# A change to a kernel

A Trainium2 kernel in Tile for eight cores. Each change is traced through the code before it is run; then its result is given, and at the end why.

## The inputs

From the reference program:

~~~python
D_MODEL = 1024
BATCH = 1
SEQ = 256
DEPTH = 2
N_HEADS = 16
HEAD_DIM = D_MODEL // N_HEADS
MOBA_BLOCK = 256
MOBA_TOPK = 3
Q_CHUNK = 32
ROPE_THETA = 10000.0
RWKV_HEAD = 64
RWKV_HEADS = D_MODEL // RWKV_HEAD
DECAY_LORA = 64
AAA_LORA = 64
GATE_LORA = 128
LNX_EPS = 64e-5
D_FF = ((8 * D_MODEL // 3 + 127) // 128) * 128
CONV_WIDTH = 3
N_MIXERS = 2
N_ATTN_LAYERS = (DEPTH + N_MIXERS - 1) // N_MIXERS
N_RWKV_LAYERS = DEPTH // N_MIXERS
RMS_EPS = 1e-6
kernel_name = 'moba_rwkv7_convffn_hybrid'
_first_inputs = setup_float32
_narrow_inputs = setup_float32
~~~

The reference program's inputs, by name, type and shape, before any split over the cores:

~~~text
x: bfloat16 [1, 256, 1024]
norm_mix: bfloat16 [2, 1024]
norm_ffn: bfloat16 [2, 1024]
norm_final: bfloat16 [1024]
attn_w_qkv: bfloat16 [1, 1024, 3072]
attn_w_o: bfloat16 [1, 1024, 1024]
rwkv_mu: bfloat16 [1, 6, 1024]
rwkv_w_rkv: bfloat16 [1, 3, 1024, 1024]
rwkv_w0: bfloat16 [1, 1024]
rwkv_w1: bfloat16 [1, 1024, 64]
rwkv_w2: bfloat16 [1, 64, 1024]
rwkv_a0: bfloat16 [1, 1024]
rwkv_a1: bfloat16 [1, 1024, 64]
rwkv_a2: bfloat16 [1, 64, 1024]
rwkv_g1: bfloat16 [1, 1024, 128]
rwkv_g2: bfloat16 [1, 128, 1024]
rwkv_k_k: bfloat16 [1, 1024]
rwkv_k_a: bfloat16 [1, 1024]
rwkv_r_k: bfloat16 [1, 16, 64]
rwkv_lnx_w: bfloat16 [1, 1024]
rwkv_lnx_b: bfloat16 [1, 1024]
rwkv_w_o: bfloat16 [1, 1024, 1024]
ffn_w_gate: bfloat16 [2, 1024, 2816]
ffn_w_up: bfloat16 [2, 1024, 2816]
ffn_conv_w: bfloat16 [2, 3, 2816]
ffn_conv_b: bfloat16 [2, 2816]
ffn_w_down: bfloat16 [2, 2816, 1024]
~~~

## The kernel

This version passes the check below. Lines that stand in the diff are not repeated here, as marked.

~~~python
# ... lines 1 to 4 stand in the diff
import concourse.bass as bass
from concourse import mybir
BF = mybir.dt.bfloat16
F32 = mybir.dt.float32
HF = mybir.dt.float16
I32 = mybir.dt.int32
ALU = mybir.AluOpType
ACTF = mybir.ActivationFunctionType
AX = mybir.AxisListType
CORES = ("core_a", "core_b", "hbm")
S, D, FL = 256, 1024, 352
KT = 8
MT = ((0, 128), (128, 128), (256, 96))
HS = 64.0
KAPPA = math.exp(-0.5)
def input_shard_spec():
    return {
        "attn_w_o": (None, None, CORES),
        "rwkv_w_rkv": (None, None, None, CORES),
        "rwkv_w0": (None, CORES),
        "rwkv_w2": (None, None, CORES),
        "rwkv_a0": (None, CORES),
        "rwkv_a2": (None, None, CORES),
        "rwkv_g2": (None, None, CORES),
        "rwkv_k_k": (None, CORES),
        "rwkv_k_a": (None, CORES),
        "rwkv_r_k": (None, CORES, None),
        "rwkv_lnx_w": (None, CORES),
        "rwkv_lnx_b": (None, CORES),
        "rwkv_w_o": (None, None, CORES),
        "ffn_w_gate": (None, None, CORES),
        "ffn_w_up": (None, None, CORES),
        "ffn_conv_w": (None, None, CORES),
        "ffn_conv_b": (None, CORES),
        "ffn_w_down": (None, None, CORES),
    }
def _constants():
    p = np.arange(128)
    d = p % 64
# ... lines 44 to 56 stand in the diff
    causal = np.where(j > i, np.float32(-1e30), np.float32(0.0))
    same64 = (i // 64) == (j // 64)
    j64, i64 = p[:, None] % 64, np.arange(64)[None, :]
    same16 = (j64 // 16) == (i64 // 16)
    e64 = (j64 == i64).astype(np.float32)
    cols = [
        eye, z, eye,
        z, causal,
        np.ones((128, 128), np.float32),
        np.full((128, 128), 1.0 / D, np.float32),
        same64.astype(np.float32),
        np.concatenate([(j64 < i64) & same16, (i64 < j64) & same16], axis=1).astype(np.float32),
        np.concatenate([(i64 < j64) & ~same16, e64 - 1.0 / 64], axis=1).astype(np.float32),
        np.concatenate([j64 < i64, j64 <= i64], axis=1).astype(np.float32),
        np.concatenate([e64, e64], axis=1),
    ]
    names = ["eye", "z", "eye2", "z2", "causal", "ones", "onesd", "same64", "ul16", "locen", "mk", "eye64r"]
    return np.concatenate(cols, axis=1).astype(ml_dtypes.bfloat16), names, rope, eye
def kernel(tc, ins, outs):
    nc = tc.nc
    out = outs[0]
    V, A, G, T = nc.vector, nc.scalar, nc.gpsimd, nc.tensor
    cb_np, cnames, rope_np, eye_np = _constants()
    with tc.sbuf_pool(name="w", bufs=1) as W, tc.psum_pool(name="ps", bufs=8) as PS:
        _body(tc, nc, ins, out, W, PS, V, A, G, T, cb_np, cnames, rope_np, eye_np)
def _body(tc, nc, ins, out, W, PS, V, A, G, T, cb_np, cnames, rope_np, eye_np):
    stack = contextlib.ExitStack()
    pools = [W]
    def phase(name):
        stack.close()
        pools[0] = stack.enter_context(tc.sbuf_pool(name=name, bufs=1, reuse_waits="tile"))
    def sb(name, shape, dt=BF, tag=None):
        return pools[0].tile(list(shape), dt, name=name, tag=tag or name)
    def wsb(name, shape, dt=BF, tag=None):
        return W.tile(list(shape), dt, name=name, tag=tag or name)
    def ps(name, dt=F32):
        return PS.tile([128, 512 if dt == F32 else 1024], dt, name=name, tag="ps")
    def mm(o, l, r, start=True, stop=True):
        return T.matmul(o, l, r, start=start, stop=stop)
    def act(o, i, f=ACTF.Copy, **k):
        return A.activation(o, i, f, **k)
    groups = [list(range(8))]
    pid = nc.sync.partition_id()
# ... lines 100 to 112 stand in the diff
    C2["mk"] = C2["mk"].rearrange("p (a t) -> p a t", a=2)
    C["u16"], C["l16"] = C["ul16"][:, 0:64], C["ul16"][:, 64:128]
    C["lo16"], C["cen"] = C["locen"][:, 0:64], C["locen"][:, 64:128]
    C["uin"], C["eye64"] = C["mk"][:, 64:128], C["eye64r"][:, 0:64]
    wqkv = sb("wqkv", [128, 3, KT, 128])
    for n in range(3):
# ... lines 119 to 177 stand in the diff
    e_act = [[wsb(f"e_act{l}_{m}", [128, 8, S], HF) for m in range(3)] for l in range(2)]
    e_z = wsb("e_z", [128, 8, S], HF)
    e_fin = wsb("e_fin", [128, 2, 8, 65], F32)
# ... lines 181 to 186 stand in the diff
            cc.wait_inc(s, inc, acquire=[dst])
        def ag(dst, src):
            send(dst, src, "R p f -> S p R f")
        cst = wsb("cst", [128, 4], F32)
        V.memset(cst[:, 0:1], 1e-6)
        V.memset(cst[:, 1:2], 64e-5)
        V.memset(cst[:, 2:3], 10.0 * math.log(2.0))
        V.memset(cst[:, 3:4], math.log(HS))
        def rsqrt(o, i, eps, scale=1.0, post=None):
            act(o, i, ACTF.Ln, scale=scale, bias=cst[:, eps:eps + 1])
            if post is None:
                act(o, o, ACTF.Exp, scale=-0.5)
# ... lines 199 to 208 stand in the diff
        rs = sb("rs", [128, 2], F32)
        junk = sb("junk", [128, D])
        xh = sb("xh", [128, 2, D], HF)
        xT = sb("xT", [128, KT, S], HF)
        for i in range(2):
            act(junk[:], x_sb[:, i, :], ACTF.Square, accum_out=ss[:, i:i + 1])
            rsqrt(rs[:, i:i + 1], ss[:, i:i + 1], 0, scale=1.0 / D)
            V.tensor_scalar(out=xh[:, i, :], in0=x_sb[:, i, :], scalar1=rs[:, i:i + 1], scalar2=None, op0=ALU.mult)
            t0 = ps(f"xt{i}", HF)
            for k in range(KT):
# ... lines 219 to 247 stand in the diff
            pv = ps(f"pv{i}")
            for k in range(KT):
                mm(pv[:, 0:128], xT[:, k, i * 128:(i + 1) * 128], wqkv[:, 2, k, :], k == 0, k == KT - 1)
            act(vv[:, i, :], pv[:, 0:128])
        nmx = sb("nmx", [128, 4], F32)
        sm = sb("sm", [128, 4], F32)
        rsm = sb("rsm", [128, 4], F32)
        pt0 = ps("pt0", HF)
        pt1 = ps("pt1", HF)
        pr = {}
        for i in range(2):
            w = 128 * (i + 1)
            for h in range(2):
                hp = slice(64 * h, 64 * h + 64)
                n = 2 * i + h
                sc = ps(f"sc{n}")
                mm(sc[:, 0:w], eye, cbt[:, 4 - i:5, :].rearrange("p a b -> p (a b)"), True, False)
                mm(sc[:, 0:w], qr[hp, 0, i * 128:(i + 1) * 128], qr[hp, 1, 0:w], False, True)
                V.tensor_reduce(out=nmx[:, n:n + 1], in_=sc[:, 0:w], axis=AX.X, op=ALU.max, negate=True)
                pr[n] = sb(f"pr{n}", [128, w], HF)
                act(pr[n][:], sc[:, 0:w], ACTF.Exp, bias=nmx[:, n:n + 1], accum_out=sm[:, n:n + 1])
                V.reciprocal(rsm[:, n:n + 1], sm[:, n:n + 1])
                V.tensor_scalar(out=pr[n][:], in0=pr[n][:], scalar1=rsm[:, n:n + 1], scalar2=None, op0=ALU.mult)
                T.transpose(pt0[:, h * 256 + i * 128:h * 256 + (i + 1) * 128], pr[n][:, 0:128], eyeh[:])
                if i == 1:
                    T.transpose(pt1[:, h * 128:(h + 1) * 128], pr[n][:, 128:256], eyeh[:])
        pT0 = sb("pT0", [128, 2, S], HF)
        pT1 = sb("pT1", [128, 2, 128], HF)
        V.tensor_copy(pT0[:].rearrange("p a b -> p (a b)"), pt0[:, 0:512])
        act(pT1[:].rearrange("p a b -> p (a b)"), pt1[:, 0:256])
        po = ps("po")
        for h in range(2):
            hp = slice(64 * h, 64 * h + 64)
            mm(po[hp, 0:S], vv[:, 0, hp], pT0[:, h, :], True, False)
            mm(po[hp, 128:S], vv[:, 1, hp], pT1[:, h, :], False, True)
# ... lines 283 to 301 stand in the diff
            r = wsb(f"rstd{k}", [128, S], F32)
            rsqrt(r[:], prs[:, 0:S], 0, post=cst[:, 3:4])
            return r
        gsel = wsb("gsel", [128, 3], F32)
        ph = ps("ph0")
# ... lines 307 to 335 stand in the diff
                return gs
            def conv(m, gs):
                o, w = MT[m]
                pc = ps(f"pc{l}{m}")
# ... lines 340 to 346 stand in the diff
                o, w = MT[m]
                pu[m] = ps(f"pu{l}{m}")
                for k in range(KT):
                    mm(pu[m][0:w, 0:S], wu[l][:, k, o:o + w], hall[:, k, :], k == 0, k == KT - 1)
            def fin(m):
                o, w = MT[m]
                ab = wsb(f"ab{l}{m}", [128, S], HF, tag=f"ab{m}")
                V.tensor_tensor(out=ab[0:w, :], in0=pu[m][0:w, 0:S], in1=sl[m][0:w, :], op=ALU.mult)
                ag(e_act[l][m][0:w, :, :], ab[0:w, :])
            gs0 = gate(0)
            up(0)
            conv(0, gs0)
            fin(0)
            gs1 = gate(1)
            gs2 = gate(2)
            conv(1, gs1)
            up(1)
            fin(1)
            conv(2, gs2)
# ... lines 366 to 378 stand in the diff
        wA = wall
        wB = wsb("wB", [128, KT, 640])
        for k in range(KT):
            for (c, n, mu) in ((0, 64, 1), (64, 64, 4), (128, 128, 2), (256, 128, 0), (384, 128, 3), (512, 128, 5)):
                V.tensor_scalar(out=wB[:, k, c:c + n], in0=wall[:, k, c:c + n],
                                scalar1=col("mu", 8 * mu + k), scalar2=None, op0=ALU.mult)
            V.tensor_tensor(out=wA[:, k, :], in0=wall[:, k, :], in1=wB[:, k, :], op=ALU.subtract)
        hv = wsb("hv", [128, 4], F32)
        V.tensor_scalar(out=hv[:, 0:1], in0=col("rwkv_w0"), scalar1=0.5, scalar2=None, op0=ALU.mult)
        V.tensor_scalar(out=hv[:, 1:2], in0=col("rwkv_a0"), scalar1=0.5, scalar2=None, op0=ALU.mult)
        V.tensor_scalar(out=hv[:, 2:3], in0=col("rwkv_k_a"), scalar1=0.5, scalar2=None, op0=ALU.mult)
        V.tensor_scalar(out=hv[:, 3:4], in0=col("rwkv_k_a"), scalar1=-0.5, scalar2=1.0, op0=ALU.mult, op1=ALU.add)
        HP = (slice(0, 64), slice(64, 128))
        NC4 = range(4)
        def ch(ap):
            return ap.rearrange("p (c t) -> p c t", c=4)
        def bc4(m):
            return m.unsqueeze(1).to_broadcast([128, 4, 64])
        cs = sb("cs", [128, S + 1], F32)
        V.memset(cs[:, 0:1], 0.0)
        xn = sb("xn", [128, KT, S + 1], HF)
        V.memset(xn[:, :, 0:1], 0.0)
        r1 = rstd(1)
        A.preload_act_table_set("exp_and_others")
# ... lines 403 to 426 stand in the diff
        V.tensor_scalar(out=xh2, in0=nw[:, 3, :], scalar1=-0.5, scalar2=None, op0=ALU.mult)
        V.tensor_scalar(out=tt_.bitcast(I32), in0=nw[:, 3, :].bitcast(I32), scalar1=0, scalar2=1,
                        op0=ALU.bitwise_not, op1=ALU.arith_shift_right)
        V.tensor_scalar(out=yy.bitcast(I32), in0=tt_.bitcast(I32), scalar1=float(0x5F3759DF), scalar2=None, op0=ALU.add)
        for _ in range(3):
            V.tensor_tensor(out=tt_, in0=yy, in1=yy, op=ALU.mult)
            V.tensor_tensor(out=tt_, in0=tt_, in1=xh2, op=ALU.mult)
            V.scalar_tensor_tensor(out=yy, in0=tt_, scalar=1.5, in1=yy, op0=ALU.add, op1=ALU.mult)
# ... lines 435 to 443 stand in the diff
        V.tensor_tensor_scan(out=cs[:, 1:S + 1], data0=onesf[:], data1=th[:, 0, :], initial=0.0, op0=ALU.add, op1=ALU.add)
        csm = sb("csm", [128, 4, 65], F32)
        mid = cs[:, 32:S:64].unsqueeze(2)
        V.tensor_tensor(out=csm[:, :, 0:64], in0=ch(cs[:, 0:S]), in1=mid.to_broadcast([128, 4, 64]), op=ALU.subtract)
        V.tensor_tensor(out=csm[:, :, 64:65], in0=cs[:, 64:S + 1:64].unsqueeze(2), in1=mid, op=ALU.subtract)
        dc = sb("dc", [128, 3], F32)
        V.tensor_tensor(out=dc[:], in0=cs[:, 96:S:64], in1=cs[:, 32:192:64], op=ALU.subtract)
        ee = sb("ee", [128, 4, 65], F32)
        ei = sb("ei", [128, 4, 64], F32)
        act(ee[:], csm[:], ACTF.Exp, scale=-0.5 * KAPPA)
        act(ei[:], csm[:, :, 1:65], ACTF.Exp, scale=0.5 * KAPPA)
        fst = sb("fst", [128, 3], F32)
# ... lines 456 to 461 stand in the diff
        V.tensor_tensor(out=kk[:], in0=prn[:, 0:S], in1=kk[:], op=ALU.mult)
        AR = sb("AR", [128, 4, 2, 64])
        V.scalar_tensor_tensor(out=AR[:, :, 0, :], in0=ch(kk[:]), scalar=-1.0, in1=ee[:, :, 0:64], op0=ALU.mult, op1=ALU.mult)
        bt = sb("bt", [128, 4, 64])
# ... lines 466 to 472 stand in the diff
        kt = sb("kt", [128, 4, 64])
# ... lines 474 to 480 stand in the diff
        glb = sb("glb", [128, S], HF)
        G.tensor_scalar(out=glb[:], in0=gl[:], scalar1=0.5, scalar2=0.5, op0=ALU.mult, op1=ALU.add)
        pv = proj("pv_", 384)
        vT = sb("vT", [128, S], HF)
        act(vT[:], pv)
        def bmm(o, L, R, start=True, stop=True, cs_=NC4):
            for c in cs_:
                for h in HP:
                    mm(o(h, c), L[h, c, :], R[h, c, :], start is True or (start == 0 and c == cs_[0]),
                       stop is True or (stop == 0 and c == cs_[-1]))
        def bank(name):
            p = ps(name)
            return p, (lambda h, c: p[h, 64 * c:64 * c + 64])
        def pk4(name, dt=HF):
            return sb(name, [128, 4, 64], dt)
        gB, _ = bank("gB")
        gA, fA = bank("gA")
        gK, _ = bank("gK")
        for c in NC4:
            for h in HP:
                mm(gB[h, 128 * c:128 * c + 128], bt[h, c, :], AR[h, c, :, :].rearrange("p a t -> p (a t)"))
        bmm(fA, AR[:, :, 0, :], bt)
        for c in NC4:
            for h in HP:
                mm(gK[h, 128 * c:128 * c + 128], kt[h, c, :], AR[h, c, :, :].rearrange("p a t -> p (a t)"))
        def wide(p):
            return p[:, :].rearrange("p (c a t) -> p c a t", c=4, a=2)
        AT, A0, AO, RB, E1 = pk4("AT"), pk4("A0"), pk4("AO"), pk4("RB"), pk4("E1")
        MK = sb("MK", [128, 4, 2, 64], HF)
        V.tensor_tensor(out=AT[:], in0=wide(gB)[:, :, 0, :], in1=bc4(C["u16"][:, 0:64]), op=ALU.mult)
        V.tensor_tensor(out=A0[:], in0=ch(gA[:, 0:S]), in1=bc4(C["l16"][:, 0:64]), op=ALU.mult)
        G.tensor_tensor(out=E1[:], in0=AT[:], in1=bc4(C["eye64"][:, 0:64]), op=ALU.add)
        ptr = ps("ptr", BF)
        for n, src in enumerate((AR[:, :, 0, :], bt, kt)):
            for c in range(4 if n == 0 else 3):
                for h in HP:
                    q = (0, 4, 7)[n] + c
                    T.transpose(ptr[h, 64 * q:64 * q + 64], src[h, c, :], eye[h, h])
        pvt, fvt = bank("pvt")
        for c in NC4:
            for h in HP:
                mm(fvt(h, c), vT[h, 64 * c:64 * c + 64], C["cen"][h, 0:64])
        tok = sb("tok", [128, 10, 64])
        act(tok[:].rearrange("p a b -> p (a b)"), ptr[:, 0:640])
        Vc = pk4("Vc")
        act(Vc[:], ch(pvt[:, 0:S]))
        Bk, Kk = tok[:, 4:7, :], tok[:, 7:10, :]
        A2, A2t, A4, A4t, A8 = pk4("A2"), pk4("A2t"), pk4("A4"), pk4("A4t"), pk4("A8")
        E2, E4, DD, NN, NT, N2T = pk4("E2"), pk4("E4"), pk4("DD"), pk4("NN"), pk4("NT"), pk4("N2T")
        Z0, Z1, Z2, Z3 = pk4("Z0"), pk4("Z1"), pk4("Z2"), pk4("Z3")
        W1, W2, W3 = pk4("W1", BF), pk4("W2", BF), pk4("W3", BF)
        def flat(a):
            return a.rearrange("p c t -> p (c t)")
        def step(name, dst, L, R, eng, add=None):
            p, f = bank(name)
            if add is not None:
                mm(p[:, 0:S], eye, flat(add[:]), True, False)
            bmm(f, L, R, True if add is None else None, True if add is None else 0)
            if eng == "A":
                act(flat(dst[:]), p[:, 0:S])
            else:
                V.tensor_copy(flat(dst[:]), p[:, 0:S])
        step("pA2", A2, AT, A0, "V")
        step("pA2t", A2t, A0, AT, "A")
        V.tensor_tensor(out=MK[:], in0=wide(gK), in1=C2["mk"].unsqueeze(1).to_broadcast([128, 4, 2, 64]), op=ALU.mult)
        step("pA4", A4, A2t, A2, "V")
        step("pA4t", A4t, A2, A2t, "A")
        step("pE2", E2, A2, E1, "V", add=E1)
        V.tensor_tensor(out=RB[:], in0=wide(gB)[:, :, 1, :], in1=bc4(C["uin"][:, 0:64]), op=ALU.mult)
        V.tensor_tensor(out=AO[:], in0=ch(gA[:, 0:S]), in1=bc4(C["lo16"][:, 0:64]), op=ALU.mult)
        step("pA8", A8, A4t, A4, "A")
        step("pZ0", Z0, MK[:, :, 0, :], Vc, "A")
        step("pE4", E4, A4, E2, "V", add=E2)
        step("pDD", DD, A8, E4, "V", add=E4)
        step("pNT", NT, AO, DD, "V")
        step("pNN", NN, DD, AO, "A")
        step("pW1", W1, DD, tok[:, 0:4, :], "A")
        step("pZ1", Z1, DD, Z0, "V")
        step("pN2T", N2T, NN, NT, "V")
        step("pW2", W2, NT, W1, "A", add=W1)
        step("pZ2", Z2, NT, Z1, "V", add=Z1)
        step("pW3", W3, N2T, W2, "A", add=W2)
        step("pZ3", Z3, N2T, Z2, "V", add=Z2)
        pgt = ps("pgt")
        mm(pgt[:, 0:S], g2[:], glb[:])
        gt = sb("gt", [128, S], F32)
        act(gt[:], pgt[:, 0:S])
        pbo = ps("pbo")
        mm(pbo[:, 0:S], C["same64"], bp[:])
        bon = sb("bon", [128, S], F32)
        V.tensor_tensor(out=bon[:], in0=pbo[:, 0:S], in1=vT[:], op=ALU.mult)
        bg = sb("bg", [128, S], F32)
        V.scalar_tensor_tensor(out=bg[:], in0=bon[:], scalar=col("rwkv_lnx_b"), in1=gt[:], op0=ALU.add, op1=ALU.mult)
        S1 = [pk4(f"S{c}", BF)[:, 0, :] for c in range(1, 4)]
        pS = [ps(f"pS{c}") for c in range(3)]
        for c in range(3):
            for h in HP:
                mm(pS[c][h, 0:64], Kk[h, c, :], Vc[h, c, :], True, False)
                mm(pS[c][h, 0:64], Bk[h, c, :], Z3[h, c, :], False, c == 0)
            if c == 0:
                V.tensor_scalar(out=S1[0], in0=pS[0][:, 0:64], scalar1=fst[:, 0:1], scalar2=None, op0=ALU.mult)
        pph = ps("pph")
        mm(pph[:, 0:128], eye, C2["eye64r"], True, False)
        for c in (1, 2):
            for h in HP:
                mm(pph[h, 64 * c - 64:64 * c], W3[h, c, :], Bk[h, c, :], False, c == 2)
        Ph = sb("Ph", [128, 2, 64])
        V.tensor_copy(flat(Ph[:]), pph[:, 0:128])
        pQ, fQ = bank("pQ")
        mm(ch(pQ[:, 0:S]), eye, AR[:, :, 1, :], True, False)
        bmm(fQ, W3, RB, None, 0, cs_=(1, 2, 3))
        Q = pk4("Q", BF)
        act(Q[:, 1:4, :], ch(pQ[:, 0:S])[:, 1:4, :])
        py, fy = bank("py")
        bmm(fy, Z3, RB, 0, None)
        bmm(fy, Vc, MK[:, :, 1, :], None, None)
        for c in (1, 2):
            for h in HP:
                mm(pS[c][h, 0:64], Ph[h, c - 1, :], S1[c - 1][h, :], False, True)
            V.tensor_scalar(out=S1[c], in0=pS[c][:, 0:64], scalar1=fst[:, c:c + 1], scalar2=None, op0=ALU.mult)
        for c in (1, 2, 3):
            for h in HP:
                mm(fy(h, c), S1[c - 1][h, :], Q[h, c, :], False, c == 3)
        ysq = sb("ysq", [128, S])
        act(ysq[:], py[:, 0:S], ACTF.Square)
        pva = ps("pva")
        mm(pva[:, 0:S], C["same64"], ysq[:])
        rv = sb("rv", [128, S], F32)
        rsqrt(rv[:], pva[:, 0:S], 1, scale=1.0 / 64)
        yw = sb("yw", [128, S], F32)
        V.scalar_tensor_tensor(out=yw[:], in0=py[:, 0:S], scalar=col("rwkv_lnx_w"), in1=gt[:], op0=ALU.mult, op1=ALU.mult)
        V.tensor_tensor(out=yw[:], in0=yw[:], in1=rv[:], op=ALU.mult)
        z = sb("z", [128, S], HF)
        V.tensor_tensor(out=z[:], in0=yw[:], in1=bg[:], op=ALU.add)
        ag(e_z[:], z[:])
        ph2 = ps("ph2")
        mm(ph2[:, 0:S], eyef[:], hf[1][:], True, False)
        for r in range(8):
            mm(ph2[:, 0:S], wo[1][:, r, :], e_z[:, r, :], False, r == 7)
# ... lines 620 to 631 stand in the diff
            V.tensor_tensor(out=fb[:, i, 0:64].bitcast(BF), in0=pf[i][:, 0:128], in1=gfin[:], op=ALU.mult)
            act(fj[:], pf[i][:, 0:128], ACTF.Square, accum_out=fb[:, i, 64:65])
        send(e_fin[:], fb[:], "R p i f -> S p i R f")
        fss = wsb("fss", [128, 2], F32)
        for i in range(2):
            V.tensor_reduce(out=fss[:, i:i + 1], in_=e_fin[:, i, :, 64:65], axis=AX.XY, op=ALU.add)
        rsqrt(fss[:], fss[:], 0, scale=1.0 / D)
        ob = wsb("ob", [128, 2, D])
        for i in range(2):
# ... lines 641 to 644 stand in the diff
~~~

## The check

Each version is built for the chip and then run in the instruction-level simulator with its race detector on. The run must end, and the outputs must be finite and agree with the reference within bounds. A version can fail by a data race, a semaphore race, a deadlock, NaN or inf, wrong values, a read of memory that it has not written, or a refusal by the build. The simulator fills memory that was never written with NaN and refuses most reads of bytes that still belong to an earlier tile. Tile gives a tile its slot at its first write; tiles of one tag take their slots in the order in which the code first writes them, while other ready work may be reordered; a deadlock over slots is found when the kernel is built.

## Change 1, to the kernel above

~~~diff
--- before.py
+++ after.py
@@ -1,4 +1,5 @@
 import contextlib
+import itertools
 import math
 import ml_dtypes
 import numpy as np
@@ -44,13 +45,8 @@
     inv = 1.0 / (10000.0 ** (np.arange(0, 64, 2, dtype=np.float32) / 64.0))
     ang = inv[d % 32][:, None] * np.arange(S, dtype=np.float32)[None, :]
     cos, sin = np.cos(ang), np.sin(ang)
-    rope = np.stack([cos * 0.125, cos, sin * 0.125, sin], axis=1).astype(np.float32)
-    rot = np.zeros((128, 128), np.float32)
-    for m in range(128):
-        if m % 64 < 32:
-            rot[m + 32, m] = -1.0
-        else:
-            rot[m - 32, m] = 1.0
+    sign = np.where(d < 32, -1.0, 1.0)[:, None]
+    rope = np.stack([cos, sign * sin], axis=1).astype(np.float32)
     eye = np.eye(128, dtype=np.float32)
     z = np.zeros((128, 128), np.float32)
     i, j = p[:, None], p[None, :]
@@ -100,13 +96,17 @@
     pid128 = pid * 128
     phase("attn")
     x_sb = sb("x_sb", [128, 2, D])
-    for i in range(2):
-        nc.scalar.dma_start(out=x_sb[:, i, :], in_=ins["x"][0, i * 128:(i + 1) * 128, :])
+    nc.scalar.dma_start(out=x_sb[:, 0, :], in_=ins["x"][0, 0:128, :])
+    nc.scalar.dma_start(out=x_sb[:, 1, :], in_=ins["x"][0, 128:256, :])
     cb_d = nc.inline_tensor(cb_np, name="cbf")
     rope_d = nc.inline_tensor(rope_np, name="ropef")
     eye_d = nc.inline_tensor(eye_np, name="eyef")
+    eyeh_d = nc.inline_tensor(eye_np.astype(np.float16), name="eyehf")
+    eyeh = wsb("eyeh", [128, 128], HF)
+    nc.sync.dma_start(out=eyeh[:], in_=eyeh_d[:, :])
+    nmr = wsb("nmr", [8, 128])
+    nc.sync.dma_start(out=nmr[:], in_=ins["norm_mix"][0:1, :].rearrange("l (j p) -> (l j) p", p=128))
     cbt = wsb("cbt", [128, len(cnames), 128])
-    nc.sync.dma_start(out=cbt[:], in_=cb_d[:, :].rearrange("p (n c) -> p n c", c=128))
     C = {n: cbt[:, k, :] for k, n in enumerate(cnames)}
     eye = C["eye"]
     C2 = {n: C[n] for n in ("mk", "eye64r")}
@@ -119,59 +119,70 @@
         nc.sync.dma_start(
             out=wqkv[:, n, :, :],
             in_=ins["attn_w_qkv"][0, :, bass.ds(pid128 + n * D, 128)].rearrange("(j p) c -> p j c", p=128))
+        if n == 0:
+            rope = sb("rope", [128, 2, S], F32)
+            nc.sync.dma_start(out=rope[:], in_=rope_d[:, :, :])
+    nc.sync.dma_start(out=cbt[:], in_=cb_d[:, :].rearrange("p (n c) -> p n c", c=128))
     xs = sb("xs", [128, 2, 128])
     nc.sync.dma_start(out=xs[:], in_=ins["x"][0, :, bass.ds(pid128, 128)].rearrange("(i p) c -> p i c", p=128))
-    rope = sb("rope", [128, 4, S], F32)
-    nc.scalar.dma_start(out=rope[:], in_=rope_d[:, :, :])
-    vec = wsb("vec", [128, 128])
+    wo = [wsb("wo0", [128, KT, 128]), wsb("wo1", [128, KT, 128])]
+    wg = [wsb(f"wg{l}", [128, KT, FL]) for l in range(2)]
+    wu = [wsb(f"wu{l}", [128, KT, FL]) for l in range(2)]
+    wd = [wsb(f"wd{l}", [128, 8, 3, 128]) for l in range(2)]
+    wall = wsb("wall", [128, KT, 640])
+    l2 = wsb("l2", [128, 128])
+    g2 = wsb("g2", [128, 128])
+    gfin = wsb("gfin", [128, 128])
+    eyef = wsb("eyef_t", [128, 128], F32)
+    def ld(out, in_, after=None):
+        i = nc.sync.dma_start(out=out, in_=in_)
+        if after is not None:
+            tc.add_manual_dep(i.ins, after.ins.name,
+                              mybir.DependencyInfo(mybir.DependencyClass.Sync, mybir.DependencyReason.DATA),
+                              reason="pace the loads")
+    def load_gu(l, after=None):
+        ld(wg[l][:], ins["ffn_w_gate"][l, :, :].rearrange("(j p) c -> p j c", p=128), after)
+        ld(wu[l][:], ins["ffn_w_up"][l, :, :].rearrange("(j p) c -> p j c", p=128), after)
+    def load_down(l, after=None):
+        dv = ins["ffn_w_down"][l, :, :].rearrange("(r f) c -> f r c", r=8)
+        for m, (o, w) in enumerate(MT):
+            ld(wd[l][0:w, :, m, :], dv[o:o + w, :, :], after)
+    def load_rkv(after=None):
+        for c, n in ((128, 1), (256, 0), (384, 2)):
+            ld(wall[:, :, c:c + 128], ins["rwkv_w_rkv"][0, n, :, :].rearrange("(j p) c -> p j c", p=128), after)
+    def load_lora(after=None):
+        for nme, c, n in (("rwkv_w1", 0, 64), ("rwkv_a1", 64, 64), ("rwkv_g1", 512, 128)):
+            ld(wall[:, :, c:c + n], ins[nme][0, :, :].rearrange("(j p) c -> p j c", p=128), after)
+        ld(l2[0:64, :], ins["rwkv_w2"][0, :, :], after)
+        ld(l2[64:128, :], ins["rwkv_a2"][0, :, :], after)
+        ld(g2[:], ins["rwkv_g2"][0, :, :], after)
+    def load_wo1(after=None):
+        ld(wo[1][:], ins["rwkv_w_o"][0, :, :].rearrange("(j p) c -> p j c", p=128), after)
+        ld(gfin[:], ins["norm_final"][bass.ds(pid128, 128)].partition_broadcast(128), after)
+    vec = wsb("vec", [96, 128])
+    vec2 = wsb("vec2", [8, FL])
+    gv = wsb("gv", [4, 128])
+    V.memset(vec[:], 0.0)
+    V.memset(gv[:], 0.0)
     NR = {}
     row = 0
-    def vrow(name, ap, n, w=128):
+    def vrow(name, ap, n):
         nonlocal row
-        nc.scalar.dma_start(out=vec[row:row + n, 0:w], in_=ap)
+        nc.gpsimd.dma_start(out=vec[row:row + n, :], in_=ap)
         NR[name] = row
         row += n
-    nc.vector.memset(vec[:], 0.0)
-    vrow("nm", ins["norm_mix"][:, :].rearrange("l (j p) -> (l j) p", p=128), 16)
-    vrow("nf", ins["norm_ffn"][:, :].rearrange("l (j p) -> (l j) p", p=128), 16)
     vrow("mu", ins["rwkv_mu"][0, :, :].rearrange("l (j p) -> (l j) p", p=128), 48)
     for nme in ("rwkv_w0", "rwkv_a0", "rwkv_k_k", "rwkv_k_a", "rwkv_lnx_w", "rwkv_lnx_b"):
         vrow(nme, ins[nme][:, :], 1)
     vrow("rwkv_r_k", ins["rwkv_r_k"][:, :, :].rearrange("a h n -> a (h n)"), 1)
-    for m, (o, w) in enumerate(MT):
-        vrow(f"cw{m}", ins["ffn_conv_w"][:, :, o:o + w].rearrange("l c p -> (l c) p"), 6, w)
-        vrow(f"cb{m}", ins["ffn_conv_b"][:, o:o + w], 2, w)
-    eyef = wsb("eyef_t", [128, 128], F32)
-    nc.scalar.dma_start(out=eyef[:], in_=eye_d[:, :])
-    eyeh = wsb("eyeh", [128, 128], HF)
-    V.tensor_copy(eyeh[:], eye)
-    wo = [wsb("wo0", [128, KT, 128]), wsb("wo1", [128, KT, 128])]
-    nc.sync.dma_start(out=wo[0][:], in_=ins["attn_w_o"][0, :, :].rearrange("(j p) c -> p j c", p=128))
-    wg = [wsb(f"wg{l}", [128, KT, FL]) for l in range(2)]
-    wu = [wsb(f"wu{l}", [128, KT, FL]) for l in range(2)]
-    wd = [wsb(f"wd{l}", [128, 8, 3, 128]) for l in range(2)]
-    def load_ffn(l):
-        nc.sync.dma_start(out=wg[l][:], in_=ins["ffn_w_gate"][l, :, :].rearrange("(j p) c -> p j c", p=128))
-        nc.sync.dma_start(out=wu[l][:], in_=ins["ffn_w_up"][l, :, :].rearrange("(j p) c -> p j c", p=128))
-        dv = ins["ffn_w_down"][l, :, :].rearrange("(r f) c -> f r c", r=8)
-        for m, (o, w) in enumerate(MT):
-            nc.sync.dma_start(out=wd[l][0:w, :, m, :], in_=dv[o:o + w, :, :])
-    load_ffn(0)
-    wall = wsb("wall", [128, KT, 640])
-    nc.sync.dma_start(out=wall[:, :, 0:64], in_=ins["rwkv_w1"][0, :, :].rearrange("(j p) c -> p j c", p=128))
-    nc.sync.dma_start(out=wall[:, :, 64:128], in_=ins["rwkv_a1"][0, :, :].rearrange("(j p) c -> p j c", p=128))
-    for c, n in ((128, 1), (256, 0), (384, 2)):
-        nc.sync.dma_start(out=wall[:, :, c:c + 128], in_=ins["rwkv_w_rkv"][0, n, :, :].rearrange("(j p) c -> p j c", p=128))
-    nc.sync.dma_start(out=wall[:, :, 512:640], in_=ins["rwkv_g1"][0, :, :].rearrange("(j p) c -> p j c", p=128))
-    l2 = wsb("l2", [128, 128])
-    nc.sync.dma_start(out=l2[0:64, :], in_=ins["rwkv_w2"][0, :, :])
-    nc.sync.dma_start(out=l2[64:128, :], in_=ins["rwkv_a2"][0, :, :])
-    g2 = wsb("g2", [128, 128])
-    nc.sync.dma_start(out=g2[:], in_=ins["rwkv_g2"][0, :, :])
-    nc.sync.dma_start(out=wo[1][:], in_=ins["rwkv_w_o"][0, :, :].rearrange("(j p) c -> p j c", p=128))
-    load_ffn(1)
-    gfin = wsb("gfin", [128, 128])
-    nc.sync.dma_start(out=gfin[:], in_=ins["norm_final"][bass.ds(pid128, 128)].partition_broadcast(128))
+    nc.gpsimd.dma_start(out=vec2[0:6, :], in_=ins["ffn_conv_w"][:, :, :].rearrange("l c p -> (l c) p"))
+    nc.gpsimd.dma_start(out=vec2[6:8, :], in_=ins["ffn_conv_b"][:, :])
+    ld(wo[0][:], ins["attn_w_o"][0, :, :].rearrange("(j p) c -> p j c", p=128))
+    ld(gv[0:1, :], ins["norm_ffn"][0:1, bass.ds(pid128, 128)])
+    ld(gv[1:2, :], ins["norm_mix"][1:2, bass.ds(pid128, 128)])
+    ld(gv[2:3, :], ins["norm_ffn"][1:2, bass.ds(pid128, 128)])
+    ld(eyef[:], eye_d[:, :])
+    load_gu(0)
     e_attn = wsb("e_attn", [128, 8, S], HF)
     e_h = [wsb(f"e_h{k}", [128, 8, S], HF) for k in range(3)]
     e_ss = [wsb(f"e_ss{k}", [8, S]) for k in range(3)]
@@ -181,6 +192,8 @@
     shared = [e_attn, e_z, e_fin] + e_h + e_ss + e_act[0] + e_act[1]
     with tc.collective(replica_groups=groups, shared_outs=[t[:] for t in shared], sems=15) as cc:
         sems = list(cc.sems)
+        stack2 = contextlib.ExitStack()
+        stack2.enter_context(tc.manual_schedule(engines={mybir.EngineType.PE, mybir.EngineType.Activation}))
         def send(dst, src, pat):
             s = sems.pop(0)
             inc = cc.remote_dma_broadcast_einops(dst, src, remote_sem=s, repeat=pat)
@@ -199,10 +212,31 @@
             else:
                 act(o, o, ACTF.Exp, scale=-0.5, bias=post)
         A.preload_act_table_set("natural_log_exp_and_others")
-        vt = ps("vt", BF)
-        T.transpose(vt[:, 0:128], vec[:], eye)
-        vc = wsb("vc", [128, 128], F32)
-        V.tensor_copy(vc[:], vt[:, 0:128])
+        wcount = itertools.count()
+        zt = wsb("zt", [128, S], HF)
+        V.memset(zt[:], 0.0)
+        def warm(n):
+            p = ps(f"warm{next(wcount)}")
+            for _ in range(n):
+                mm(p[:, 0:S], zt[:, 0:128], zt[:])
+        warm(14)
+        nmt = ps("nmt", HF)
+        nmh = wsb("nmh", [8, 128], HF)
+        V.tensor_copy(nmh[:], nmr[:])
+        T.transpose(nmt[:, 0:8], nmh[:], eyeh[0:8, 0:8])
+        nm0 = wsb("nm0", [128, 8], F32)
+        V.tensor_copy(nm0[:], nmt[:, 0:8])
+        vc = wsb("vc", [128, 96], F32)
+        vc2 = wsb("vc2", [128, 24], F32)
+        def columns():
+            vt = ps("vt", BF)
+            T.transpose(vt[:, 0:96], vec[:], eye[0:96, 0:96])
+            V.tensor_copy(vc[:], vt[:, 0:96])
+            vt2 = ps("vt2", BF)
+            for m, (o, w) in enumerate(MT):
+                T.transpose(vt2[0:w, 8 * m:8 * m + 8], vec2[:, o:o + w], eye[0:8, 0:8])
+            V.tensor_copy(vc2[:, 0:16], vt2[:, 0:16])
+            V.tensor_copy(vc2[0:96, 16:24], vt2[0:96, 16:24])
         def col(name, k=0, n=1, p=128):
             return vc[0:p, NR[name] + k:NR[name] + k + n]
         ss = sb("ss", [128, 2], F32)
@@ -219,29 +253,23 @@
                 T.transpose(t0[:, k * 128:(k + 1) * 128], xh[:, i, k * 128:(k + 1) * 128], eyeh[:])
             V.tensor_tensor(
                 out=xT[:, :, i * 128:(i + 1) * 128], in0=t0[:, :].rearrange("p (k t) -> p k t", t=128),
-                in1=col("nm", 0, 8).unsqueeze(2).to_broadcast([128, 8, 128]), op=ALU.mult)
+                in1=nm0[:].unsqueeze(2).to_broadcast([128, 8, 128]), op=ALU.mult)
         onesf = wsb("onesf", [128, S], F32)
         V.memset(onesf[:], 1.0)
-        wrot = sb("wrot", [128, 2, KT, 128])
-        wqk5 = wqkv[:, 0:2, :, :].rearrange("p n k (h x f) -> p (n k h) x f", h=2, x=2)
-        wr5 = wrot[:].rearrange("p n k (h x f) -> p (n k h) x f", h=2, x=2)
-        V.tensor_scalar(out=wr5[:, :, 0, :], in0=wqk5[:, :, 1, :], scalar1=-1.0, scalar2=None, op0=ALU.mult)
-        G.tensor_copy(wr5[:, :, 1, :], wqk5[:, :, 0, :])
         pq = [ps("pq0"), ps("pq1")]
         prt = [ps("prt0"), ps("prt1")]
-        for n in range(2):
-            for k in range(KT):
-                mm(pq[n][:, 0:S], wqkv[:, n, k, :], xT[:, k, :], k == 0, k == KT - 1)
-        for n in range(2):
-            for k in range(KT):
-                mm(prt[n][:, 0:S], wrot[:, n, k, :], xT[:, k, :], k == 0, k == KT - 1)
         rt1 = sb("rt1", [128, 2, S], F32)
         rt2 = sb("rt2", [128, 2, S], F32)
         qr = sb("qr", [128, 2, S], F32)
         for n in range(2):
-            V.tensor_tensor(out=rt1[:, n, :], in0=pq[n][:, 0:S], in1=rope[:, n, :], op=ALU.mult)
-        for n in range(2):
-            V.tensor_tensor(out=rt2[:, n, :], in0=prt[n][:, 0:S], in1=rope[:, 2 + n, :], op=ALU.mult)
+            for k in range(KT):
+                mm(pq[n][:, 0:S], wqkv[:, n, k, :], xT[:, k, :], k == 0, k == KT - 1)
+            for k in range(KT):
+                mm(prt[n][:, 0:S], wqkv[:, n, k, :].rearrange("p (h x f) -> p h x f", h=2, x=2)[:, :, ::-1, :],
+                   xT[:, k, :], k == 0, k == KT - 1)
+            sc_ = 0.125 if n == 0 else 1.0
+            V.scalar_tensor_tensor(out=rt1[:, n, :], in0=pq[n][:, 0:S], scalar=sc_, in1=rope[:, 0, :], op0=ALU.mult, op1=ALU.mult)
+            V.scalar_tensor_tensor(out=rt2[:, n, :], in0=prt[n][:, 0:S], scalar=sc_, in1=rope[:, 1, :], op0=ALU.mult, op1=ALU.mult)
             V.tensor_tensor(out=qr[:, n, :], in0=rt1[:, n, :], in1=rt2[:, n, :], op=ALU.add)
         vv = sb("vv", [128, 2, 128], HF)
         for i in range(2):
@@ -283,19 +311,22 @@
         aT = sb("aT", [128, S], HF)
         V.tensor_copy(aT[:], po[:, 0:S])
         ag(e_attn[:], aT[:])
+        columns()
+        warm(18)
         hf = [wsb(f"hf{k}", [128, S], F32) for k in range(3)]
         def emit_h(k, ph, gcol):
             hb = wsb(f"hb{k}", [128, S], HF, tag="hb")
             act(hb[:], ph, ACTF.Copy, scale=gcol)
             ag(e_h[k][:], hb[:])
-            V.tensor_copy(hf[k][:], ph)
             sq = wsb(f"sq{k}", [128, S], tag="sq")
             act(sq[:], ph, ACTF.Square)
+            V.tensor_copy(hf[k][:], ph)
             pss = ps(f"pss{k}")
             mm(pss[0:1, 0:S], C["onesd"][:, 0:1], sq[:])
             ssb = wsb(f"ssb{k}", [1, S], tag="ssb")
             V.tensor_copy(ssb[:], pss[0:1, 0:S])
             send(e_ss[k][:], ssb[:], "R p f -> S (R p) f")
+            warm(14)
         def rstd(k):
             prs = ps(f"prs{k}")
             mm(prs[:, 0:S], C["ones"][0:8, :], e_ss[k][:])
@@ -307,29 +338,28 @@
         mm(ph[:, 0:S], xs[:, 0, :], cbt[:, 0:2, :].rearrange("p a b -> p (a b)"), True, False)
         mm(ph[:, 0:S], xs[:, 1, :], cbt[:, 1:3, :].rearrange("p a b -> p (a b)"), False, False)
         for r in range(8):
-            mm(ph[:, 0:S], wo[0][:, r, :], e_attn[:, r, :], False, r == 7)
-        gv = wsb("gv", [4, 128])
-        nc.vector.memset(gv[:], 0.0)
-        nc.sync.dma_start(out=gv[0:1, :], in_=ins["norm_ffn"][0:1, bass.ds(pid128, 128)])
-        nc.sync.dma_start(out=gv[1:2, :], in_=ins["norm_mix"][1:2, bass.ds(pid128, 128)])
-        nc.sync.dma_start(out=gv[2:3, :], in_=ins["norm_ffn"][1:2, bass.ds(pid128, 128)])
+            i = mm(ph[:, 0:S], wo[0][:, r, :], e_attn[:, r, :], False, r == 7)
+        load_rkv(i)
+        load_lora(i)
         pgv = ps("pgv", BF)
         T.transpose(pgv[:, 0:4], gv[:], C["eye"][0:4, 0:4])
         V.tensor_scalar(out=gsel[:], in0=pgv[:, 0:3], scalar1=1.0 / HS, scalar2=None, op0=ALU.mult)
         emit_h(0, ph[:, 0:S], gsel[:, 0:1])
-        def ffn(l, hall, r, down):
+        def ffn(l, hall, r, resid, down):
             dgs = wsb(f"dgs{l}", [128, 3, 3, 128])
             for m, (o, w) in enumerate(MT):
                 for c in range(3):
                     V.tensor_scalar(out=dgs[0:w, m, c, 0:w], in0=eye[0:w, 0:w],
-                                    scalar1=col(f"cw{m}", 3 * l + c, 1, w), scalar2=None, op0=ALU.mult)
+                                    scalar1=vc2[0:w, 8 * m + 3 * l + c:8 * m + 3 * l + c + 1], scalar2=None, op0=ALU.mult)
             pg, pu, sl = {}, {}, {}
             A.preload_act_table_set("silu_and_others")
             def gate(m):
                 o, w = MT[m]
                 pg[m] = ps(f"pg{l}{m}")
                 for k in range(KT):
-                    mm(pg[m][0:w, 0:S], wg[l][:, k, o:o + w], hall[:, k, :], k == 0, k == KT - 1)
+                    i = mm(pg[m][0:w, 0:S], wg[l][:, k, o:o + w], hall[:, k, :], k == 0, k == KT - 1)
+                if m == 0:
+                    load_down(l, i) if l == 0 else None
                 gs = wsb(f"gs{l}{m}", [128, S + 2], HF, tag=f"gs{m}")
                 V.memset(gs[:, 0:2], 0.0)
                 V.tensor_tensor(out=gs[0:w, 2:S + 2], in0=pg[m][0:w, 0:S], in1=r[0:w, :], op=ALU.mult)
@@ -340,7 +370,7 @@
                 for c in range(3):
                     mm(pc[0:w, 0:S], dgs[0:w, m, c, 0:w], gs[0:w, c:c + S], c == 0, c == 2)
                 s0 = wsb(f"s0{l}{m}", [128, S], F32, tag=f"s0{m}")
-                act(s0[0:w, :], pc[0:w, 0:S], ACTF.Silu, bias=col(f"cb{m}", l, 1, w))
+                act(s0[0:w, :], pc[0:w, 0:S], ACTF.Silu, bias=vc2[0:w, 8 * m + 6 + l:8 * m + 7 + l])
                 sl[m] = wsb(f"sl{l}{m}", [128, S], F32, tag=f"sl{m}")
                 V.tensor_tensor(out=sl[m][0:w, :], in0=s0[0:w, :], in1=r[0:w, :], op=ALU.mult)
             def up(m):
@@ -366,13 +396,13 @@
             up(2)
             A.preload_act_table_set("natural_log_exp_and_others")
             fin(2)
+            resid()
             for m, (o, w) in enumerate(MT):
                 for c in range(8):
                     down(m, c, w, m == 2 and c == 7)
         r0 = rstd(0)
         ph1 = ps("ph1")
-        mm(ph1[:, 0:S], eyef[:], hf[0][:], True, False)
-        ffn(0, e_h[0], r0, lambda m, c, w, last: mm(
+        ffn(0, e_h[0], r0, lambda: mm(ph1[:, 0:S], eyef[:], hf[0][:], True, False), lambda m, c, w, last: mm(
             ph1[:, 0:S], wd[0][0:w, c, m, :], e_act[0][m][0:w, c, :], False, last))
         emit_h(1, ph1[:, 0:S], gsel[:, 1:2])
         phase("rwkv")
@@ -403,24 +433,31 @@
         for k in range(KT):
             eng = G if k % 3 == 2 else V
             eng.tensor_tensor(out=xn[:, k, 1:S + 1], in0=e_h[1][:, k, :], in1=r1[:], op=ALU.mult)
-        def proj(name, c):
+        def proj(name, c, between=None):
             p = ps(name)
             for k in range(KT):
+                if k == 4 and between is not None:
+                    between()
                 mm(p[:, 0:S], wA[:, k, c:c + 128], xn[:, k, 1:S + 1], k == 0, False)
-                mm(p[:, 0:S], wB[:, k, c:c + 128], xn[:, k, 0:S], False, k == KT - 1)
+                i = mm(p[:, 0:S], wB[:, k, c:c + 128], xn[:, k, 0:S], False, k == KT - 1)
+            if name == "pk":
+                load_wo1(i)
+                load_gu(1, i)
+                load_down(1, i)
             return p[:, 0:S]
         pk = proj("pk", 128)
         ksq = sb("ksq", [128, S])
         act(ksq[:], pk, ACTF.Square, scale=col("rwkv_k_k"))
         kk = sb("kk", [128, S], F32)
         V.tensor_scalar(out=kk[:], in0=pk, scalar1=col("rwkv_k_k"), scalar2=None, op0=ALU.mult)
-        pl = proj("pl", 0)
+        pn = ps("pn")
+        def norms():
+            for i in range(2):
+                mm(pn[:, 2 * i:2 * i + 2], ksq[:, 128 * i:128 * i + 128], C["same64"][:, 0:128:64])
+        pl = proj("pl", 0, norms)
         lo = sb("lo", [128, S], HF)
         act(lo[0:64, :], pl[0:64, :], ACTF.Tanh)
         V.tensor_copy(lo[64:128, :], pl[64:128, :])
-        pn = ps("pn")
-        for i in range(2):
-            mm(pn[:, 2 * i:2 * i + 2], ksq[:, 128 * i:128 * i + 128], C["same64"][:, 0:128:64])
         nw = sb("nw", [128, 4, 4], F32)
         xh2, yy, tt_ = nw[:, 0, :], nw[:, 1, :], nw[:, 2, :]
         V.tensor_scalar(out=nw[:, 3, :], in0=pn[:, 0:4], scalar1=1e-24, scalar2=None, op0=ALU.max)
@@ -435,9 +472,11 @@
         rnb = sb("rnb", [128, 4, 64], F32)
         G.tensor_copy(rnb[:], yy.unsqueeze(2).to_broadcast([128, 4, 64]))
         pwa = ps("pwa")
-        mm(pwa[:, 0:S], l2[0:64, :], lo[0:64, :])
         pal = ps("pal")
-        mm(pal[:, 0:S], l2[64:128, :], lo[64:128, :])
+        def loras():
+            mm(pwa[:, 0:S], l2[0:64, :], lo[0:64, :])
+            mm(pal[:, 0:S], l2[64:128, :], lo[64:128, :])
+        pr_ = proj("pr", 256, loras)
         th = sb("th", [128, 2, S], F32)
         act(th[:, 0, :], pwa[:, 0:S], ACTF.Tanh, scale=0.5, bias=hv[:, 0:1])
         act(th[:, 1, :], pal[:, 0:S], ACTF.Tanh, scale=0.5, bias=hv[:, 1:2])
@@ -456,6 +495,7 @@
         act(fst[:], dc[:], ACTF.Exp, scale=-0.5 * KAPPA)
         kf = sb("kf", [128, S], F32)
         G.tensor_scalar(out=kf[:], in0=th[:, 1, :], scalar1=hv[:, 2:3], scalar2=hv[:, 3:4], op0=ALU.mult, op1=ALU.add)
+        pgl = proj("pgl", 512)
         prn = ps("prn")
         for i in range(2):
             mm(prn[:, 128 * i:128 * i + 128], rnb[:, 2 * i:2 * i + 2, :].rearrange("p h k -> p (h k)"), eyef[:])
@@ -466,7 +506,6 @@
         bb = sb("bb", [128, S], F32)
         V.scalar_tensor_tensor(out=bb[:], in0=th[:, 1, :], scalar=1.0, in1=kk[:], op0=ALU.add, op1=ALU.mult)
         V.scalar_tensor_tensor(out=bt[:], in0=ch(bb[:]), scalar=0.5, in1=ei[:], op0=ALU.mult, op1=ALU.mult)
-        pr_ = proj("pr", 256)
         V.tensor_tensor(out=AR[:, :, 1, :], in0=ch(pr_), in1=ee[:, :, 1:65], op=ALU.mult)
         k2 = sb("k2", [128, S], F32)
         V.tensor_tensor(out=k2[:], in0=pk, in1=kf[:], op=ALU.mult)
@@ -474,7 +513,6 @@
         G.tensor_tensor(out=kt[:], in0=ch(k2[:]), in1=ei[:], op=ALU.mult)
         bp = sb("bp", [128, S], HF)
         V.scalar_tensor_tensor(out=bp[:], in0=pr_, scalar=col("rwkv_r_k"), in1=k2[:], op0=ALU.mult, op1=ALU.mult)
-        pgl = proj("pgl", 512)
         gl = sb("gl", [128, S], F32)
         act(gl[:], pgl, ACTF.Tanh, scale=0.5)
         A.preload_act_table_set("natural_log_exp_and_others")
@@ -620,12 +658,13 @@
         emit_h(2, ph2[:, 0:S], gsel[:, 2:3])
         r2 = rstd(2)
         pf = [ps("pf0"), ps("pf1")]
-        for i in range(2):
-            mm(pf[i][:, 0:128], hf[2][:, i * 128:(i + 1) * 128], eyef[:], True, False)
+        def resid1():
+            for i in range(2):
+                mm(pf[i][:, 0:128], hf[2][:, i * 128:(i + 1) * 128], eyef[:], True, False)
         def down1(m, c, w, last):
             for i in range(2):
                 mm(pf[i][:, 0:128], e_act[1][m][0:w, c, i * 128:(i + 1) * 128], wd[1][0:w, c, m, :], False, last)
-        ffn(1, e_h[2], r2, down1)
+        ffn(1, e_h[2], r2, resid1, down1)
         fb = wsb("fb", [128, 2, 65], F32)
         fj = wsb("fj", [128, 128])
         for i in range(2):
@@ -641,4 +680,5 @@
             V.tensor_scalar(out=ob[:, i, :].rearrange("p (r f) -> p r f", r=8), in0=e_fin[:, i, :, 0:64].bitcast(BF),
                             scalar1=fss[:, i:i + 1], scalar2=None, op0=ALU.mult)
             nc.sync.dma_start(out=out[0, i * 128:(i + 1) * 128, :], in_=ob[:, i, :])
+        stack2.close()
         stack.close()
~~~

### Trace

1. Hunks in order, no judgement.
 - `itertools` import.
 - `rope` shrinks from four planes to two (`cos`, `sign * sin`), and `rot` goes.
 - `eyeh` now arrives by DMA from an fp16 inline tensor. `nmr` [8,128] is new. The `cbt` load moves after `wqkv`, and `rope` is loaded inside that loop.
 - Weight loads become helpers on the sync queue with an optional `after` edge.
 - `vec` is cut to 96 rows, `vec2` [8,352] is new, `gv` is loaded early.
 - `tc.manual_schedule` covers PE and Activation through `stack2`.
 - `warm`, `nmt`/`nm0`, and `columns()` giving `vc` and `vc2`.
 - `wrot` goes: a reversed view of `wqkv` feeds `prt`, and two `scalar_tensor_tensor` apply scale and rope.
 - `emit_h` swaps two readers and adds `warm(14)`.
 - `ffn` gains `resid` and reads `vc2`.
 - `proj` gains `between`; `pn`, `pwa`, `pal`, `pr`, `pgl` move.
 - `resid1` and `stack2.close()`.

2. Rope arithmetic. The old `wrot` put minus the upper half in x=0 and the lower half in x=1, times sin. The new stationary view `[:, :, ::-1, :]` lists columns 32..63, 0..31, 96..127, 64..95, so `prt` row 0 holds q[32] and row 32 holds q[0]. `sign = np.where(d < 32, -1.0, 1.0)` gives row 0 minus and row 32 plus, matching the old values. `sc_` is 0.125 for n=0 and 1.0 for n=1, as the old planes were. `rope[:]` [128,2,256] matches `rope_d`. The values agree.

3. Is that stationary operand legal? Its partitions come from dim 0; the later dims are steps 64, -32, 1 with counts 2, 2, 32, all within one 128-element row. The Trainium skill (SBUF) says an operand is a start address with step/count pairs, with every later dim a step along the partition, and three free dims fit a 4-D layout. The start element, 32, is 2-byte aligned. The TensorE page allows negative column steps for fast weight load, though it does not speak of this nested form. Nothing printed refuses it; whether the slice syntax takes a negative step rests on the builder. Kept as the residual doubt.

4. `nm0`: `nmr` rows are `(l j)` of `norm_mix[0:1]`, eight rows, the old `col("nm", 0, 8)`. `T.transpose(nmt[:, 0:8], nmh[:], eyeh[0:8, 0:8])` is fp16 throughout with an even count of 8, so pairs fill aligned words. `eyeh` and `nmr` are both fully written by their DMAs.

5. `vec`: `V.memset(vec[:], 0.0)` precedes the DMAs; rows used are 48 + 6 + 1 = 55 of 96, so the transpose of 96 rows reads only written bytes. Do any dropped names survive? `nm`, `nf`, `cw`, `cb` have no remaining `col` use; `mu`, the six vectors and `rwkv_r_k` stay in `NR`. `columns()` runs after the attention gather and before the first `col`, in `rwkv`; `nm0` serves the earlier use.

6. `vec2`: rows 0..5 are `(l c)`, rows 6..7 are the biases, each 352 wide, so every byte is written. For m=0, columns 0..7; m=1, 8..15; m=2 (o=256, w=96), 16..23 on partitions 0..95. The copies take 0:16 on 128 partitions and 16:24 on 96, exactly the written part. The reader index `8*m+3*l+c` for m=2, l=1, c=2 is 21; the bias is `8*m+6+l` = 23. Both are inside, on `0:w`. This closes.

7. Late loads: does any reader come first in the code? `load_rkv(i)` and `load_lora(i)` fill `wall` columns 0..639 (0-64, 64-128, 128-512 in three, 512-640) before `wB` is formed, and `l2`, `g2` before `loras` and `pgt`. `load_down(0, i)` is traced in `gate(0)`, before the `down` calls. `load_wo1`, `load_gu(1)`, `load_down(1)` are traced in `proj("pk")`, before `ph2` and `ffn(1)`. `load_gu(0)` and `wo[0]` are early. Tile sees each write before its read.

8. Can the `after` edges close a cycle? Each load waits for a matmul traced earlier: the last `wo[0]` matmul, the last of `gate(0)`, the last of `pk`. None of those reads the bytes its load writes: `pk` uses `wall`/`wB`, and the loads fill `wo[1]`, `gfin`, `wg[1]`, `wu[1]`, `wd[1]`. If the edge pointed the other way, the matmul would wait on a load that needs nothing from it, again no loop.

9. Does fixed PE/Activation order strand a PSUM slot among eight? Attention first writes: warm0, `nmt`, `xt0`, `xt1`, `pq0`, `prt0`, `pq1`, `prt1`, then `pv0`, `pv1`; each has its reader right behind in the code. `sc0`, `pt0`, `sc1`, `sc2`, `pt1`, `sc3`, `po` never hold more than about four with readers still to come.
 In rwkv: `pk`, `pl`, `pn`, `pr`, `pwa`, `pal`, `pgl`, `prn`. When `prn` is written, `pk`, `pr`, `pgl` still have readers to come; `pl`, `pn`, `pwa`, `pal` have had theirs. The next, `pv_`, therefore finds a slot.

10. The interleaves. In `proj("pl", 0, norms)`, at k=4 the PE waits for `ksq`, which Activation makes from `pk`, and `pk` is finished. In `proj("pr", 256, loras)`, `lo` needs `pl`, whose group closed before `pr` began. The open group and the inserted one lie in different tiles, hence different banks, so the `first_mm` clearing of the bank described by the skill's PSUM page cannot touch the open sum. Activation then has `th`, `ee`, `ei`, `fst`, `gl`, and `pgl` is issued before `prn`, so `gl` does not wait on anything behind it. No cycle.

11. `resid`: `ph1` is now first written by the start=True identity matmul, after `fin(2)`; the `down` matmuls all use start=False, the last with stop. Every `down` follows `resid()`. `pf0`/`pf1` likewise, in separate tiles. The lambda positions match `(resid, down)`.

12. `warm`: `zt` is memset to zero, and the repeated writes to one bank come from one engine whose matmuls the TensorE page says complete in program order. The tile has no reader, so its release follows its own writes. `emit_h` swapping the Square and the copy leaves two readers of `ph` on two engines, which Tile orders by bank.

13. Activation tables: `rstd(0)` precedes the Silu preload, `conv(2)` precedes the return to the log/exp set, and all Tanh lie between `exp_and_others` and the preload after `gl`. Sends still number 1+3+3+6+1+1 = 15, equal to `sems=15`. Space: `W` gains under 2 KiB, and the attention pool loses `wrot` and half of `rope`.

14. Weighing: no fault was met. Riskiest new access is the reversed `wqkv` stationary view; its bytes are those of the `wqkv` load, and `sign` in `rope` closes its values. What remains is refusal by the build over that slice or the manual order. The forecast is a pass.

Verdict before the run: it passes the check (chance of passing: 80 in 100).

### Result

The version was refused by the build.

~~~text
AssertionError: matmul: the stationary operand (lhsT) lowers to [[3072, 128], [64, 2], [-32, 2], [1, 32]], which must be a [K, M] pattern with exactly one free dimension (got 4 dims including the partition dim); slice or rearrange lhsT so its free dims merge (the compiler back end: "RHS AP can only have one free dimension")
~~~

## Trying a fix

The message refuses the `prt` matmul's `lhsT`. Pair by pair, [3072, 128] is the partitions (3·8·128 elements a row of `wqkv`), then [64, 2] the heads, [-32, 2] the reversed halves and [1, 32] the columns. From element 32 a merged second dim would step by 32, not -32, so nothing folds, and a stationary operand may have one free dimension. The slice `[:, :, ::-1, :]` set this off; step 3 wrongly let three free dims pass. A repair that keeps one matmul per k has to supply 128 evenly stepped columns in swapped order. Two copies into a contiguous `wrot` do that; `sign` stays in `rope`, so neither copy negates. Four 32-column matmuls would also serve, but they open four accumulation groups in each bank. No other printed `lhsT` has this form.

~~~diff
--- before.py
+++ after.py
@@ -259,4 +259,9 @@
         pq = [ps("pq0"), ps("pq1")]
         prt = [ps("prt0"), ps("prt1")]
+        wrot = sb("wrot", [128, 2, KT, 128])
+        wqk5 = wqkv[:, 0:2, :, :].rearrange("p n k (h x f) -> p (n k h) x f", h=2, x=2)
+        wr5 = wrot[:].rearrange("p n k (h x f) -> p (n k h) x f", h=2, x=2)
+        V.tensor_copy(wr5[:, :, 0, :], wqk5[:, :, 1, :])
+        G.tensor_copy(wr5[:, :, 1, :], wqk5[:, :, 0, :])
         rt1 = sb("rt1", [128, 2, S], F32)
         rt2 = sb("rt2", [128, 2, S], F32)
@@ -266,6 +271,5 @@
                 mm(pq[n][:, 0:S], wqkv[:, n, k, :], xT[:, k, :], k == 0, k == KT - 1)
             for k in range(KT):
-                mm(prt[n][:, 0:S], wqkv[:, n, k, :].rearrange("p (h x f) -> p h x f", h=2, x=2)[:, :, ::-1, :],
-                   xT[:, k, :], k == 0, k == KT - 1)
+                mm(prt[n][:, 0:S], wrot[:, n, k, :], xT[:, k, :], k == 0, k == KT - 1)
             sc_ = 0.125 if n == 0 else 1.0
             V.scalar_tensor_tensor(out=rt1[:, n, :], in0=pq[n][:, 0:S], scalar=sc_, in1=rope[:, 0, :], op0=ALU.mult, op1=ALU.mult)
~~~

`wrot[:, n, k, :]` is 128 contiguous columns, so the operand has one free dimension, and the two copies write every byte of it. They wait only for the `wqkv` loads, so the fixed PE order gains no cycle. The 4 KiB per partition stood in the passing kernel, whose `rope` was larger. The main risk is a second fault that the refusal hid, in the manual schedule or the paced loads; a pass is likelier. Chance of passing: 77 in 100.

The patched version passed the check.

The pass confirms that `wrot[:, n, k, :]` is accepted and that the refusal hid no second fault the check finds; the patched version was not run on a chip. The patch cures the fault. It gives up the copy-free rotation: `wrot` and two copies return, though the sign stays in `rope`. Both copies span n=0 and n=1, so the first `prt` group also waits for the second `wqkv` load; copies per n would avoid that.

## Why change 1 failed

The deciding rule comes from the message, which quotes the compiler back end: the stationary operand must be a [K, M] pattern with exactly one free dimension. A view that is legal as a general operand can still be refused as a matmul's weights. Before the change these lines were protected because `V.tensor_scalar` and `G.tensor_copy` wrote the rotated weights into `wrot`, and the matmul read adjacent columns of it.

On a chip. The build refuses this version, so no program exists and nothing reaches a chip.

The trace in hindsight. Step 3 stood on the right operand and computed its dims correctly, then closed on "three free dims fit a 4-D layout". The SBUF page gives that layout as the general operand encoding; that a matmul's weights may use all of it was assumed. The step also leaned on the fast-weight-load range, which speaks of a single column step. The sentence "Nothing printed refuses it" closed a question on the absence of a rule.

The doubt it kept, whether the slice syntax takes a negative step, was the wrong one: the slice lowered.

The code held a hint. The stationary operand of the `prn` matmul is flattened by `.rearrange("p h k -> p (h k)")`, and the removed `wrot` had kept the rotated weights contiguous. Step 14 named this access as the riskiest and left a refusal by the build open, without counting the free dims against what the matmul accepts. Its other doubt, the manual order, did not come true: the patched version keeps that order and passes.

Step 9 has a slip that did not decide the result. It says of the attention tiles that each has its reader right behind it, but `warm0` has no reader, as step 12 says. Its slot waits only for its own matmuls, so the count of slots stands.

To carry over. When a change replaces a copied, contiguous matmul weight by a rearranged or reversed view, write out the view's [step, count] list and check that the free dims of the stationary operand merge into exactly one.
